# A change to a kernel

A Trainium2 kernel in Tile for eight cores. Each change is traced through the code before it is run; then its result is given, and at the end why.

## The inputs

From the reference program:

~~~python
D_MODEL = 1024
BATCH = 1
SEQ = 1024
DEPTH = 1
D_MIX = D_MODEL
D_CONV = D_MIX // 2
CONV_GROUPS = 8
D_GLA = D_MIX - D_CONV
GLA_HEADS = 4
HEAD_V = D_GLA // GLA_HEADS
HEAD_K = HEAD_V // 2
D_GLA_K = GLA_HEADS * HEAD_K
GATE_RANK = 16
GATE_NORMALIZER = 16.0
CHUNK = 64
D_FF = 2816
CONV_WIDTH = 3
EPS = 1e-6
SPLIT_SIZES = (D_CONV, D_CONV, D_CONV,
               D_GLA_K, D_GLA_K, D_GLA, D_GLA,
               GATE_RANK, GATE_RANK)
D_IN = sum(SPLIT_SIZES)
kernel_name = "hybrid_shortconv_gla_convffn_encoder"
_drawn_inputs = setup_float32
def setup_float32(seed: int = 0) -> dict:
    key = jax.random.key(0)
    ks = jax.random.split(key, 20)
    f32 = jnp.float32
    nrm = lambda k, shape, scale: jax.random.normal(k, shape, f32) * scale
    gain = lambda k, shape: 1.0 + 0.05 * jax.random.normal(k, shape, f32)
    return {
        "x": jax.random.normal(ks[0], (BATCH, SEQ, D_MODEL), f32),
        "norm_mix_pre": gain(ks[1], (DEPTH, D_MODEL)),
        "norm_mix_post": gain(ks[2], (DEPTH, D_MODEL)),
        "norm_ffn_pre": gain(ks[3], (DEPTH, D_MODEL)),
        "norm_ffn_post": gain(ks[4], (DEPTH, D_MODEL)),
        "w_in": nrm(ks[5], (DEPTH, D_MODEL, D_IN), D_MODEL ** -0.5),
        "conv_a": nrm(ks[6], (DEPTH, CONV_WIDTH, D_CONV), CONV_WIDTH ** -0.5),
        "gate_up_fwd": nrm(ks[7], (DEPTH, GATE_RANK, D_GLA_K), GATE_RANK ** -0.5),
        "gate_bias_fwd": nrm(ks[8], (DEPTH, D_GLA_K), 0.1),
        "gate_up_bwd": nrm(ks[9], (DEPTH, GATE_RANK, D_GLA_K), GATE_RANK ** -0.5),
        "gate_bias_bwd": nrm(ks[10], (DEPTH, D_GLA_K), 0.1),
        "gla_head_norm": gain(ks[11], (DEPTH, HEAD_V)),
        "w_out": nrm(ks[12], (DEPTH, D_MIX, D_MODEL), D_MIX ** -0.5),
        "w_up": nrm(ks[13], (DEPTH, D_MODEL, 2 * D_FF), D_MODEL ** -0.5),
        "conv_ffn": nrm(ks[14], (DEPTH, CONV_WIDTH, 2 * D_FF), CONV_WIDTH ** -0.5),
        "w_down": nrm(ks[15], (DEPTH, D_FF, D_MODEL), D_FF ** -0.5),
    }
def setup_float32(seed=0):
    import zlib
    import numpy as np
    out = dict(_drawn_inputs(seed))
    spreads = {}
    factors = {'gate_bias_fwd': 4.621, 'gate_bias_bwd': 4.306}
    for name, (base, spread) in spreads.items():
        noise = np.random.default_rng([zlib.crc32(name.encode()), seed]).standard_normal(out[name].shape)
        drawn = base * np.exp(spread * noise) if base else spread * noise
        out[name] = jnp.asarray(drawn.astype(out[name].dtype))
    for name, factor in factors.items():
        out[name] = (out[name] * factor).astype(out[name].dtype)
    return out
def setup_inputs():
    return {k: jnp.asarray(v).astype(jnp.bfloat16) for k, v in setup_float32(0).items()}
~~~

## The kernel

This version passes the check below. Parts that the changes do not touch are left out, as marked.

~~~python
import math
import concourse.bass as bass
from concourse import mybir
from concourse.libnrt import (
    TRN2_NUM_CORES_PER_NODE,
    PhysicalAddress,
    get_dma_mask_from_physical,
    logical_to_physical_core_id,
)
from concourse.kernels.custom_comms.operand import DstId, remote_transfer
BF = mybir.dt.bfloat16
F32 = mybir.dt.float32
ACT = mybir.ActivationFunctionType
OP = mybir.AluOpType
ET = mybir.EngineType
P = 128
T = 1024
D = 1024
KT = 8
DFF = 2816
HF = DFF // 2
NF = HF // P
EPS = 1e-6
OWN = 130
OWX = 132
def input_shard_spec():
    return {
        "gate_up_fwd": (None, None, ("core_a", "core_b")),
        "gate_up_bwd": (None, None, ("core_a", "core_b")),
        "gate_bias_fwd": (None, ("core_a", "core_b")),
        "gate_bias_bwd": (None, ("core_a", "core_b")),
    }
class Peers:
    def __init__(self, arm):
        self.r = arm.logical % 8
        self.base = arm.logical - self.r
        self.par = arm.node_id_4 & 1
        self.me = arm.pa.phys
    def phys(self, r):
        return logical_to_physical_core_id(self.base + r, self.par, trn_type="TRN2")
    def mask(self, r):
        return get_dma_mask_from_physical(self.me, self.phys(r))
    def mask_from(self, a, b):
        return get_dma_mask_from_physical(self.phys(a), self.phys(b))
    def send(self, r, mask, sem, src, dst):
        pa = PhysicalAddress.from_phys(self.phys(r))
        return remote_transfer(
            dst_ids=[DstId(rid=pa.rid, pnc=pa.pnc)],
            dma_engine_mask=mask,
            remote_sem=sem.sem,
            src=src,
            dst=dst,
        )
    def spread(self, n=2):
        taken, masks = 0, {}
        order = sorted(range(8), key=lambda d: bin(self.mask(d)).count("1"))
        for d in order:
            free = self.mask(d) & ~taken
            mine = [e for e in range(16) if free >> e & 1][:n]
            assert len(mine) == n
            masks[d] = sum(1 << e for e in mine)
            taken |= masks[d]
        return masks
def kernel(tc, ins, outs):
    nc = tc.nc
# ... lines 66 to 76 left out
    with contextlib.ExitStack() as st:
# ... lines 78 to 84 left out
        def ps(shape, dt=F32):
            return psum.tile(shape, dt, tag="ps", name="ps")
        mst = contextlib.ExitStack()
        mix = mst.enter_context(tc.sbuf_pool(name="mix", bufs=1))
        def after(inst, other):
            tc.add_manual_dep(
                inst.ins, other.ins.name,
                mybir.DependencyInfo(mybir.DependencyClass.Sync, mybir.DependencyReason.DATA),
                reason="bounded prefetch",
            )
        xts = [mix.tile([P, D], BF, tag="xt", bufs=8, name="xt") for _ in range(8)]
        xw = act.tile([P, D], BF, name="xw")
        prowA = const.tile([10, P], BF, name="prowA")
        wr = mix.tile([P, KT, 224], BF, tag="wr", name="wr")
        w_in_k = w_in.rearrange("(k p) c -> p k c", p=P)
        for i in range(8):
            nc.sync.dma_start(out=xts[i][:], in_=x[i * P:(i + 1) * P, :])
            if i == 0:
                nc.sync.dma_start(out=prowA[0:8, :], in_=ins["norm_mix_pre"][0].rearrange("(k p) -> k p", p=P))
            if i == 1:
                nc.sync.dma_start(out=wr[:, :, 0:64], in_=w_in_k[:, :, bass.ds(pid * 64 + 2048, 64)])
                nc.sync.dma_start(out=wr[:, :, 64:96], in_=w_in_k[:, :, 3072:3104])
        nc.sync.dma_start(out=wr[:, :, 160:224], in_=w_in_k[:, :, bass.ds(head * 64 + 1792, 64)])
        nc.sync.dma_start(out=wr[:, :, 96:160], in_=w_in_k[:, :, bass.ds(head * 64 + 1536, 64)])
        nc.sync.dma_start(out=xw[:], in_=x[bass.ds(pid * P, P), :])
        nc.scalar.preload_act_table_set("natural_log_exp_and_others")
        warm = mix.tile([P, D], BF, tag="junk", bufs=1, name="junk")
        nc.vector.memset(warm[:], 0.0)
        wps = ps([P, 512])
        for _ in range(4):
            nc.tensor.matmul(wps[:], warm[:, 0:P], warm[:, 0:512], start=True, stop=True)
        ident = const.tile([P, P], BF, name="ident")
        nc.gpsimd.memset(ident[:], 1.0)
        nc.gpsimd.affine_select(
            out=ident[:], in_=ident[:], pattern=[[1, P]], compare_op=OP.is_equal,
            fill=0.0, base=0, channel_multiplier=-1,
        )
        prow = const.tile([102, P], BF, name="prow")
        gup = const.tile([32, P], BF, name="gup")
        nc.gpsimd.memset(gup[:], 0.0)
        gp = nc.gpsimd
        gp.dma_start(out=prowA[8:9, 0:64], in_=ins["gate_bias_fwd"][0:1, :])
        gp.dma_start(out=prowA[8:9, 64:128], in_=ins["gate_bias_bwd"][0:1, :])
        gp.dma_start(out=gup[0:16, 0:64], in_=ins["gate_up_fwd"][0])
        gp.dma_start(out=gup[16:32, 64:128], in_=ins["gate_up_bwd"][0])
        gp.dma_start(out=prowA[9:10, :], in_=ins["gla_head_norm"][0:1, :])
        w2 = wts.tile([P, KT, 2048], BF, tag="wbig", name="w2")
        cf = ins["conv_ffn"][0]
        rows = [
            (66, 78, ins["conv_a"][0].rearrange("t (k p) -> (t k) p", p=P)),
            (78, 86, ins["norm_mix_post"][0].rearrange("(k p) -> k p", p=P)),
            (86, 94, ins["norm_ffn_pre"][0].rearrange("(k p) -> k p", p=P)),
            (94, 102, ins["norm_ffn_post"][0].rearrange("(k p) -> k p", p=P)),
        ]
        for t in range(3):
            rows.append((11 * t, 11 + 11 * t, cf[t, bass.ds(u * HF, HF)].rearrange("(k p) -> k p", p=P)))
            rows.append((33 + 11 * t, 44 + 11 * t, cf[t, bass.ds(u * HF + DFF, HF)].rearrange("(k p) -> k p", p=P)))
        for c0, s0 in ((0, 512), (512, 1024), (1024, 0), (1536, 2560)):
            for hh in range(2):
                nc.sync.dma_start(
                    out=w2[:, :, c0 + 256 * hh:c0 + 256 * hh + 256],
                    in_=w_in_k[:, :, s0 + 256 * hh:s0 + 256 * hh + 256],
                )
                for a, b, src in rows[:2]:
                    nc.sync.dma_start(out=prow[a:b, :], in_=src)
                rows = rows[2:]
        dgp = const.tile([P, KT, P], BF, name="dgp")
        wo = wts.tile([P, KT, D], BF, tag="wmid", name="wo")
        wo_v = w_out.rearrange("(k p) c -> p k c", p=P)
        pieces = []
        for k2 in range(8):
            pieces.append(nc.sync.dma_start(out=wo[:, k2:k2 + 1, :], in_=wo_v[:, k2:k2 + 1, :]))
        wug = wts.tile([P, KT, HF], BF, name="wug")
        wuv = wts.tile([P, KT, HF], BF, name="wuv")
        w_up_k = w_up.rearrange("(k p) c -> p k c", p=P)
        def bounded(inst, n=3):
            after(inst, pieces[-n])
            pieces.append(inst)
        held = []
        for c0 in range(0, HF, 256):
            n = min(256, HF - c0)
            for wt, o0 in ((wug, 0), (wuv, DFF)):
                d_ = nc.sync.dma_start(out=wt[:, :, c0:c0 + n], in_=w_up_k[:, :, bass.ds(u * HF + (o0 + c0), n)])
                bounded(d_)
                if len(pieces) == 9:
                    held.append(d_)
        ones_d = const.tile([P, P], BF, name="ones_d")
        nc.vector.memset(ones_d[:], 1.0 / D)
        ones_e = const.tile([P, P], BF, name="ones_e")
        nc.vector.memset(ones_e[:], 1.0 / P)
        sgn = const.tile([P, 2], F32, name="sgn")
        nc.vector.memset(sgn[0:64, 0:1], 1.0 / 16)
        nc.vector.memset(sgn[64:128, 0:1], -1.0 / 16)
        nc.vector.memset(sgn[0:64, 1:2], -1.0 / 16)
        nc.vector.memset(sgn[64:128, 1:2], 1.0 / 16)
        epsc = const.tile([P, 1], F32, name="epsc")
        nc.vector.memset(epsc[:], EPS)
        mhalf = const.tile([P, 2], F32, name="mhalf")
        nc.vector.memset(mhalf[:], -0.5)
        lnq = const.tile([P, 1], F32, name="lnq")
        nc.vector.memset(lnq[:], math.log(0.125))
        g_pre_t = const.tile([P, 8], F32, name="g_pre_t")
        g_pre = g_pre_t[:]
        pB = const.tile([P, 2], F32, name="pB")
        bias = pB[:, 0:1]
        hnorm = pB[:, 1:2]
        def gpre():
            ptp = ps([P, 8], BF)
            nc.tensor.transpose(ptp[:], prowA[0:8, :], ident[0:8, 0:8])
            nc.vector.tensor_copy(g_pre_t[:], ptp[:])
        def biases():
            ptb = ps([P, 10], BF)
            nc.tensor.transpose(ptb[:], prowA[:], ident[0:10, 0:10])
            nc.vector.tensor_copy(pB[:], ptb[:, 8:10])
        def rsqrt(dst, src, eps, tmp=None):
            t_ = dst if tmp is None else tmp
            nc.scalar.activation(t_, src, ACT.Ln, bias=epsc[:] if eps else 0.0)
            nc.scalar.activation(dst, t_, ACT.Exp, scale=-0.5)
        o_got = act.tile([P, 4, OWN], BF, name="o_got")
        h2 = act.tile([P, KT, OWN], BF, name="h2")
        g_got = act.tile([P, NF, P], BF, name="g_got")
# ... lines 206 to 210 left out
        def arms():
            return tc.SwitchCoreId([ET.Pool], n=TRN2_NUM_CORES_PER_NODE)
        wa = wts.tile([P, KT, 224], BF, name="wa")
        def wv():
            nc.vector.tensor_tensor(
                wa[:, :, 0:96], wr[:, :, 0:96], g_pre.unsqueeze(2).broadcast_to([P, KT, 96]), OP.mult)
        def wqk():
            nc.gpsimd.tensor_tensor(
                wa[:, :, 96:224], wr[:, :, 96:224], g_pre.unsqueeze(2).broadcast_to([P, KT, 128]), OP.mult)
        dup = const.tile([P, 2, 2, 64], BF, name="dup")
        for a in range(2):
            nc.gpsimd.tensor_copy(dup[:, a, :, :], ident[:, 64 * a:64 * a + 64].unsqueeze(1).broadcast_to([P, 2, 64]))
        xT = act.tile([P, KT, T + 4], BF, tag="xT", name="xT")
        nc.vector.memset(xT[:, :, 0:2], 0.0)
        nc.vector.memset(xT[:, :, T + 2:T + 4], 0.0)
        ms = const.tile([P, 9], F32, name="ms")
        rs = const.tile([P, 9], F32, name="rs")
        rs2 = const.tile([P, 8], F32, name="rs2")
        vtok = mix.tile([P, 8, 64], BF, name="vtok")
        lrT = mix.tile([32, T + 1], BF, name="lrT")
        nc.vector.memset(lrT[:, 0:1], 0.0)
        X = mix.tile([P, T], F32, name="X")
        Xc = X[:].rearrange("p (c t) -> p c t", t=P)
        q_in = mix.tile([P, T], BF, name="q_in")
        k_in = mix.tile([P, T], BF, name="k_in")
        ktok = mix.tile([P, 8, P], BF, name="ktok")
        lnx = const.tile([P, 9], F32, name="lnx")
# ... lines 238 to 242 left out
        def stats(i, eng=nc.scalar):
            src = xts[i] if i < 8 else xw
            vec = eng is nc.vector
            junk = mix.tile([P, D], BF, tag="junkv" if vec and i < 8 else "junk", bufs=1, name="junk")
            if vec:
                nc.vector.scalar_tensor_tensor(junk[:], src[:], 1.0 / D, src[:], OP.mult, OP.mult, accum_out=ms[:, i:i + 1])
            else:
                nc.scalar.activation(junk[:], src[:], ACT.Square, scale=1.0 / 32, accum_out=ms[:, i:i + 1])
        def roots(i, n=1):
            rsqrt(rs[:, i:i + n], ms[:, i:i + n], EPS, tmp=lnx[:, i:i + n])
        def rootp(i):
            nc.gpsimd.tensor_scalar(lnx[:, i:i + 2], ms[:, i:i + 2], EPS, 0.0, OP.add, OP.add)
            nc.gpsimd.tensor_tensor(rs[:, i:i + 2], lnx[:, i:i + 2], mhalf[:], OP.pow)
        def root2(i):
            nc.gpsimd.tensor_tensor(rs2[:, i:i + 2], rs[:, i:i + 2], rs[:, i:i + 2], OP.mult)
        def transp(i):
            xt = xts[i]
            tp = ps([P, KT, P], BF)
            for k in range(KT):
                nc.tensor.transpose(tp[:, k, :], xt[:, k * P:(k + 1) * P], ident[:])
            nc.vector.tensor_copy(xT[:, :, 2 + i * P:2 + (i + 1) * P], tp[:])
        def vlm(i):
            if i % 2 == 0:
                vt_ = ps([P, 192 + P])
                vls[i] = vls[i + 1] = vt_[:, 0:192].rearrange("p (a c) -> p a c", a=2)
                grs[i] = grs[i + 1] = vt_[:, 192:192 + P]
            vl = vls[i][:, i % 2, :]
            for k in range(KT):
                nc.tensor.matmul(vl, xT[:, k, 2 + i * P:2 + (i + 1) * P], wa[:, k, 0:96], start=k == 0, stop=k == KT - 1)
        def gram(i):
            for k in range(KT):
                xc = xT[:, k, 2 + i * P:2 + (i + 1) * P]
                nc.tensor.matmul(grs[i], xc, xc, start=k == 0, stop=k == KT - 1)
        def gdiag(i):
            gd = mix.tile([P, P], BF, tag="gd", bufs=2, name="gd")
            nc.vector.scalar_tensor_tensor(gd[:], grs[i], 1.0 / D, ident[:], OP.mult, OP.mult, accum_out=ms[:, i:i + 1])
        def lrt_(i):
            lrt = mix.tile([P, 32], BF, tag="lrt", bufs=3, name="lrt")
            nc.scalar.activation(lrt[:], vls[i][:, i % 2, 64:96], ACT.Copy, scale=rs[:, i:i + 1])
            lrts[i] = lrt
        def vt(i):
            nc.vector.tensor_tensor(
                vtok[:, i:i + 2, :], vls[i][:, :, 0:64], rs2[:, i:i + 2].unsqueeze(2).broadcast_to([P, 2, 64]), OP.mult)
        def lrm(i):
            hf = i // 4
            if i % 4 == 0:
                lrps[hf] = ps([32, 512], BF)
            nc.tensor.transpose(lrps[hf][:, (i % 4) * P:(i % 4 + 1) * P], lrts[i][:], ident[:])
            if i % 4 == 3:
                nc.scalar.copy(lrT[:, 1 + hf * 512:1 + (hf + 1) * 512], lrps[hf][:])
        kqp, kqs = [None] * 2, [None] * 2
        def kqm(hf, k0, k1):
            if k0 == 0:
                kqp[hf] = ps([P, 512])
            for k in range(k0, k1):
                nc.tensor.matmul(
                    kqp[hf][:], wa[:, k, 96:224],
                    xT[:, k, 2 + hf * 512:2 + (hf + 1) * 512], start=k == 0, stop=k == KT - 1)
        def kqc(hf):
            kqs[hf] = mix.tile([P, 512], BF, tag="kqs", bufs=2, name="kqs")
            nc.scalar.copy(kqs[hf][:], kqp[hf][:])
        def kqd(hf):
            for a in (1, 0):
                qk[2 * hf + a] = ps([P, 512])
                nc.tensor.matmul(qk[2 * hf + a][:], dup[:, a, :, :].rearrange("p d f -> p (d f)"), kqs[hf][:], start=True, stop=True)
        pres = [None] * 2
        eqk = [None] * 2
        def prem(hf):
            pre = ps([P, 512])
            nc.tensor.matmul(pre[0:64, :], gup[:, 0:64], lrT[:, 1 + hf * 512:513 + hf * 512], start=True, stop=True)
            nc.tensor.matmul(pre[64:128, :], gup[:, 64:128], lrT[:, hf * 512:512 + hf * 512], start=True, stop=True)
            pres[hf] = pre
        abs_, mns = [None] * 2, [None] * 2
        def gate_abs(hf):
            ab = mix.tile([P, 512], F32, tag="ab", bufs=2, name="ab")
            nc.scalar.activation(ab[:], pres[hf][:], ACT.Abs, bias=bias)
            abs_[hf] = ab
        def gate_ex(hf):
            nc.scalar.activation(abs_[hf][:], abs_[hf][:], ACT.Exp, scale=-1.0)
        def gate_ln(hf):
            nc.scalar.activation(abs_[hf][:], abs_[hf][:], ACT.Ln, bias=1.0)
        def gate_min(hf):
            mn = mix.tile([P, 512], F32, tag="mn", bufs=2, name="mn")
            nc.vector.tensor_scalar(mn[:], pres[hf][:], bias, 0.0, OP.add, OP.min)
            mns[hf] = mn
        def gate_scan(hf):
            sl = slice(hf * 512, (hf + 1) * 512)
            mn = mns[hf]
            nc.vector.tensor_tensor_scan(
                X[:, sl], mn[:], abs_[hf][:], 0.0 if hf == 0 else X[:, 511:512], OP.add, OP.subtract)
        def gate_dd(hf):
            dd = mns[hf][:].rearrange("p (c t) -> p c t", t=P)
            nc.vector.tensor_tensor(
                dd, Xc[:, 4 * hf:4 * hf + 4, :],
                Xc[:, 4 * hf:4 * hf + 4, 64:65].broadcast_to([P, 4, P]), OP.subtract,
            )
        eks, eqs = [None] * 2, [None] * 2
        def gate_ek(hf):
            eks[hf] = mix.tile([P, 512], BF, tag="ee", bufs=4, name="ek")
            nc.scalar.activation(eks[hf][:], mns[hf][:], ACT.Exp, scale=sgn[:, 1:2])
        def gate_eq(hf):
            eqs[hf] = mix.tile([P, 512], BF, tag="ee", bufs=4, name="eq")
            nc.scalar.activation(eqs[hf][:], mns[hf][:], ACT.Exp, scale=sgn[:, 0:1], bias=lnq[:])
        def kscaled(hf):
            sl = slice(hf * 512, (hf + 1) * 512)
            nc.vector.tensor_tensor(k_in[:, sl], qk[2 * hf + 1][:], eks[hf][:], OP.mult)
        def qscaled(hf):
            sl = slice(hf * 512, (hf + 1) * 512)
            nc.vector.tensor_tensor(q_in[:, sl], qk[2 * hf][:], eqs[hf][:], OP.mult)
        def ktm(hf):
            kt = ps([P, 4, P], BF)
            for c in range(4):
                nc.tensor.transpose(kt[:, c, :], k_in[:, (4 * hf + c) * P:(4 * hf + c + 1) * P], ident[:])
            nc.scalar.copy(ktok[:, 4 * hf:4 * hf + 4, :], kt[:])
        am = mix.tile([P, 2, 8, P], BF, tag="wr", name="am")
        scs = {}
        def scm(hf, d):
            sc = ps([P, 4, P])
            for c in range(4):
                cs = slice((4 * hf + c) * P, (4 * hf + c + 1) * P)
                nc.tensor.matmul(sc[:, c, :], k_in[64 * d:64 * d + 64, cs], q_in[64 * d:64 * d + 64, cs], start=True, stop=True)
            scs[hf, d] = sc
        def amc(hf, d):
            dst = am[:, d, 4 * hf:4 * hf + 4, :]
            if d == 0 or hf == 0:
                nc.scalar.copy(dst, scs[hf, d][:])
            else:
                nc.vector.tensor_copy(dst, scs[hf, d][:])
            sg = 1 if d == 0 else -1
            nc.gpsimd.affine_select(
                out=dst, in_=dst, pattern=[[0, 4], [sg, P]], compare_op=OP.is_ge,
                fill=0.0, base=0, channel_multiplier=-sg,
            )
        hO = act.tile([P, KT, OWX], BF, name="hO")
        xo = act.tile([P, KT, OWX], BF, name="xo")
        ms0 = const.tile([P, OWN], F32, name="ms0")
        emr = const.tile([P, OWN], BF, name="emr")
        rown = const.tile([P, OWX], F32, name="rown")
        def own_x():
            nc.gpsimd.tensor_copy(xo[:], xT[:, :, bass.ds(pid * P, OWX)])
            sq = mix.tile([P, KT, OWX], BF, tag="junk", bufs=1, name="junk")
            nc.vector.tensor_tensor(sq[:], xo[:], xo[:], OP.mult)
            nc.gpsimd.tensor_tensor(hO[:], xo[:], g_pre.unsqueeze(2).broadcast_to([P, KT, OWX]), OP.mult)
            return sq
        def own_ms(sq):
            msp = ps([P, OWX])
            for k in range(KT):
                nc.tensor.matmul(msp[:], ones_d[:], sq[:, k, :], start=k == 0, stop=k == KT - 1)
            return msp
        def own_ln(msp):
            nc.scalar.activation(rown[:], msp[:], ACT.Ln, bias=epsc[:])
        def own_exp(msp):
            nc.scalar.activation(rown[:], rown[:], ACT.Exp, scale=-0.5)
            nc.scalar.activation(ms0[:], msp[:, 1:131], ACT.Identity, bias=epsc[:])
        def own_scale():
            nc.gpsimd.tensor_tensor(hO[:], hO[:], rown[:].unsqueeze(1).broadcast_to([P, KT, OWX]), OP.mult)
            nc.gpsimd.tensor_scalar(emr[:], ms0[:], EPS, 0.0, OP.mult, OP.add)
        arg = const.tile([P, 2, 8], F32, name="arg")
        fac = const.tile([P, 2, 8], F32, name="fac")
        dec = const.tile([P, 8], F32, name="dec")
        kvs = mix.tile([P, 8, 64], F32, tag="ab", bufs=2, name="ab")
        sp = mix.tile([P, 8, 64], BF, name="sp")
        osb = mix.tile([P, 8, OWN], BF, tag="junkv", bufs=1, name="junk")[0:64, :, :]
        def args():
            nc.gpsimd.tensor_tensor(arg[0:64, 0, 1:8], Xc[0:64, 1:8, 64], Xc[0:64, 0:7, 127], OP.subtract)
            nc.gpsimd.tensor_tensor(arg[64:128, 0, 0:7], Xc[64:128, 0:7, 64], Xc[64:128, 1:8, 0], OP.subtract)
            nc.gpsimd.tensor_tensor(arg[0:64, 1, :], Xc[0:64, :, 127], Xc[0:64, :, 64], OP.subtract)
            nc.gpsimd.tensor_tensor(arg[64:128, 1, ::-1], Xc[64:128, :, 0], Xc[64:128, :, 64], OP.subtract)
        def facs():
            nc.scalar.activation(fac[:], arg[:], ACT.Exp, scale=sgn[:, 0:1])
        def decs():
            nc.gpsimd.tensor_tensor(dec[0:64, :], fac[0:64, 0, :], fac[0:64, 1, :], OP.mult)
            nc.gpsimd.tensor_tensor(dec[64:128, :], fac[64:128, 0, ::-1], fac[64:128, 1, :], OP.mult)
        kvh = []
        def kvm(hf):
            if hf == 0:
                kvh.append(ps([P, 8, 64]))
            kv = kvh[0]
            for c in range(4 * hf, 4 * hf + 4):
                nc.tensor.matmul(kv[0:64, c, :], ktok[:, c, 0:64], vtok[:, c, :], start=True, stop=True)
                nc.tensor.matmul(kv[64:128, 7 - c, :], ktok[:, c, 64:128], vtok[:, c, :], start=True, stop=True)
        def states(fills):
            kv = kvh[0]
            nc.vector.tensor_tensor(kvs[:], kv[:], fac[:, 1, :].unsqueeze(2).broadcast_to([P, 8, 64]), OP.mult)
            for n in range(1, 7):
                nc.vector.scalar_tensor_tensor(kvs[:, n, :], kvs[:, n - 1, :], dec[:, n:n + 1], kvs[:, n, :], OP.mult, OP.add)
                if n < 5:
                    spc(n - 1)
                fills[n]()
            nc.vector.tensor_tensor(
                sp[0:64, 5:8, :], kvs[0:64, 4:7, :], fac[0:64, 0, 5:8].unsqueeze(2).broadcast_to([64, 3, 64]), OP.mult)
            nc.vector.tensor_tensor(
                sp[64:128, 0:3, :], kvs[64:128, 6:3:-1, :], fac[64:128, 0, 0:3].unsqueeze(2).broadcast_to([64, 3, 64]), OP.mult)
        def spc(n):
            nc.scalar.mul(sp[0:64, n + 1, :], kvs[0:64, n, :], fac[0:64, 0, n + 1:n + 2])
            nc.scalar.mul(sp[64:128, 6 - n, :], kvs[64:128, n, :], fac[64:128, 0, 6 - n:7 - n])
        ops_ = [None] * 2
        def om(hf):
            op = ps([64, 4, P])
            for c in range(4):
                cc_ = 4 * hf + c
                nc.tensor.matmul(op[:, c, :], vtok[:, cc_, :], am[:, 0, cc_, :], start=c == 0, stop=False, skip_group_check=True)
                nc.tensor.matmul(op[:, c, :], vtok[:, cc_, :], am[:, 1, cc_, :], start=False, stop=False, skip_group_check=True)
            ops_[hf] = op
        def oi(hf):
            op = ops_[hf]
            for c in range(4):
                cc_ = 4 * hf + c
                cs = slice(cc_ * P, (cc_ + 1) * P)
                nc.tensor.matmul(op[:, c, :], sp[:, cc_, :], q_in[:, cs], start=False, stop=True, skip_group_check=True)
        def oc(hf):
            op, oth = ops_[hf], ops_[1 - hf]
            if hf == 0:
                cp = nc.scalar.copy
                cp(osb[0:64, 0:4, 1:129], op[:])
                cp(osb[0:64, 1:4, 0], op[:, 0:3, 127])
                cp(osb[0:64, 0:3, 129], op[:, 1:4, 0])
                cp(osb[0:64, 3, 129:130], oth[:, 0, 0:1])
            else:
                cp = nc.vector.tensor_copy
                cp(osb[0:64, 4:8, 1:129], op[:])
                cp(osb[0:64, 5:8, 0], op[:, 0:3, 127])
                cp(osb[0:64, 4:7, 129], op[:, 1:4, 0])
                return cp(osb[0:64, 4, 0:1], oth[:, 3, 127:128])
        yT = act.tile([P, KT, OWN], BF, name="yT")
        cv = act.tile([P, 4, 3, OWX], BF, name="cv")
        mcv = act.tile([P, 4, OWX], BF, name="mcv")
        dg = act.tile([P, 3, 4, P], BF, name="dg")
        sgo = act.tile([P, 4, OWN], BF, name="sgo")
        pT = const.tile([P, 102], F32, name="pT")
        pgs = [None] * 2
        egs = [None] * 2
        def params():
            ptp2 = ps([P, 102], BF)
            nc.tensor.transpose(ptp2[:], prow[:], ident[0:102, 0:102])
            nc.vector.tensor_copy(pT[:], ptp2[:])
        def convm(j):
            pj = ps([P, 3, OWX])
            for a in range(3):
                c0 = 512 * a + j * P
                for k in range(KT):
                    nc.tensor.matmul(pj[:, a, :], w2[:, k, c0:c0 + P], hO[:, k, :], start=k == 0, stop=k == KT - 1)
            nc.scalar.copy(cv[:, j, :, :], pj[:])
            nc.gpsimd.tensor_tensor(mcv[:, j, :], cv[:, j, 0, :], cv[:, j, 1, :], OP.mult)
        def diag(j, n):
            for t in range(3):
                nc.gpsimd.tensor_tensor(
                    dg[:, t, j:j + n, :], ident[:].unsqueeze(1).broadcast_to([P, n, P]),
                    pT[:, 66 + 4 * t + j:66 + 4 * t + j + n].unsqueeze(2).broadcast_to([P, n, P]), OP.mult)
        def convt(j, n):
            yp = ps([P, n, OWN])
            for jj in range(n):
                for t in range(3):
                    nc.tensor.matmul(yp[:, jj, :], dg[:, t, j + jj, :], mcv[:, j + jj, t:t + OWN], start=t == 0, stop=t == 2)
            nc.vector.tensor_tensor(yT[:, j:j + n, :], yp[:], cv[:, j:j + n, 2, 1:131], OP.mult)
        def gom(j2):
            pg = ps([P, 2, OWN])
            for jj in range(2):
                c0 = 1536 + (2 * j2 + jj) * P
                for k in range(KT):
                    nc.tensor.matmul(pg[:, jj, :], w2[:, k, c0:c0 + P], hO[:, k, 1:131], start=k == 0, stop=k == KT - 1)
            pgs[j2] = pg
        def goa(j2):
            eg = work.tile([P, 2, OWN], F32, tag="eg", bufs=2, name="eg")
            nc.scalar.activation(eg[:], pgs[j2][:], ACT.Abs)
            nc.scalar.activation(eg[:], eg[:], ACT.Exp, scale=-1.0)
            nc.scalar.activation(eg[:], eg[:], ACT.Ln, bias=1.0)
            egs[j2] = eg
        def gob(j2):
            eg, pg = egs[j2], pgs[j2]
            nc.vector.scalar_tensor_tensor(eg[:], pg[:], 0.0, eg[:], OP.min, OP.subtract)
            nc.scalar.activation(eg[:], eg[:], ACT.Exp)
        def goc(j2):
            nc.vector.scalar_tensor_tensor(sgo[:, 2 * j2:2 * j2 + 2, :], egs[j2][:], hnorm, pgs[j2][:], OP.mult, OP.mult)
        def warmup(n):
            wt_ = ps([P, 512])
            for _ in range(n):
                nc.tensor.matmul(wt_[:], ident[:], w2[:, 0, 0:512], start=True, stop=True)
        V, A = nc.vector, nc.scalar
        with tc.manual_schedule(engines={ET.PE, ET.Activation, ET.DVE, ET.Pool}):
            nc.gpsimd.memset(arg[:], 0.0)
            nc.gpsimd.memset(sp[:], 0.0)
            nc.gpsimd.memset(osb[0:64, 0, 0:1], 0.0)
            nc.gpsimd.memset(osb[0:64, 7, OWN - 1:OWN], 0.0)
            transp(0)
            gpre()
# ... lines 529 to 552 left out
            wqk()
            vt(0)
            transp(5)
            vlm(4)
# ... lines 557 to 562 left out
            gdiag(5)
            vt(2)
            lrm(2)
            lrm(3)
            roots(4, 2)
            transp(7)
            vlm(6)
            biases()
            prem(0)
            lrt_(4)
            lrt_(5)
            kqm(0, 0, 2)
            roots(6, 2)
            vlm(7)
            root2(4)
            sq = own_x()
            root2(6)
            lrm(4)
            lrm(5)
            gate_abs(0)
            kqm(0, 2, 4)
            lrt_(6)
            lrt_(7)
            gate_ex(0)
            gate_min(0)
            lrm(6)
            lrm(7)
            msp = own_ms(sq)
            own_ln(msp)
            gate_ln(0)
            gate_scan(0)
            kqm(0, 4, 6)
            prem(1)
            gate_abs(1)
            own_exp(msp)
            own_scale()
            gate_ex(1)
            kqm(0, 6, 8)
            kqm(1, 0, 8)
            gate_ln(1)
            gate_min(1)
            gate_dd(0)
            gate_scan(1)
            kqc(0)
            gate_ek(0)
            kqc(1)
            gate_eq(0)
            kqd(0)
            kqd(1)
            gate_dd(1)
            args()
            facs()
            gate_ek(1)
            gate_eq(1)
            decs()
            kscaled(0)
            vt(4)
            vt(6)
            kscaled(1)
            qscaled(0)
            qscaled(1)
            params()
            gom(0)
            gom(1)
            ktm(0)
            ktm(1)
            scm(0, 0)
            scm(0, 1)
            kvm(0)
            kvm(1)
            amc(0, 0)
            amc(0, 1)
            scm(1, 0)
            scm(1, 1)
            g_post, g_ffn = pT[:, 78:86], pT[:, 86:94]
            ones_x = const.tile([P, KT, P], BF, name="ones_x")
            ones_z = const.tile([P, KT, P], BF, name="ones_z")
            gpf = const.tile([P, KT], F32, name="gpf")
            xog = act.tile([P, KT, OWN], BF, name="xog")
            side = []
            for m in range(KT):
                side.append((ones_x[:, m, :], ones_d[:], g_post[:, m:m + 1], 2.0))
                side.append((ones_z[:, m, :], ones_d[:], g_post[:, m:m + 1], g_post[:, m:m + 1]))
            def fill(n, eng=nc.vector):
                for _ in range(min(n, len(side))):
                    dst, src, a, b = side.pop(0)
                    eng.tensor_scalar(dst, src, a, b, OP.mult, OP.mult)
            def xogp(a, b):
                for m in range(a, b):
                    nc.gpsimd.tensor_scalar(xog[:, m, :], xo[:, m, 1:131], g_ffn[:, m:m + 1], 0.0, OP.mult, OP.add)
            nop = lambda: None
            states({1: lambda: amc(1, 0), 2: lambda: amc(1, 1), 3: nop, 4: nop, 5: nop, 6: nop})
            fill(8)
            nc.gpsimd.tensor_tensor(gpf[:], g_post, g_ffn, OP.mult)
            diag(0, 2)
            convm(0)
            om(0)
            om(1)
            goa(0)
            oi(0)
            oi(1)
            oc(0)
            oc_last = oc(1)
            after(held[0], oc_last)
            xogp(0, 2)
            for arm in arms():
                pe = Peers(arm)
                masks = pe.spread()
                hh, uu = pe.r // 2, pe.r % 2
                cc.remote_dma_fused([
                    pe.send(d, masks[d], s_o, osb[0:64, d, :], o_got[64 * uu:64 * uu + 64, hh, :]) for d in range(8)
                ])
            goa(1)
            convm(1)
            diag(2, 2)
            gob(0)
            gob(1)
            goc(0)
            goc(1)
            fill(8)
            convm(2)
            convt(0, 2)
            convm(3)
            zps = [ps([P, 3, OWN]) for _ in range(3)]
            grp = ((0, 3), (3, 3), (6, 2))
            def zm(g, ks):
                g0, gn = grp[g]
                for m in range(gn):
                    for k in ks:
                        nc.tensor.matmul(
                            zps[g][:, m, :], wo[:, k, (g0 + m) * P:(g0 + m + 1) * P], yT[:, k, :],
                            start=m == 0 and k == 0, stop=k == KT - 1, skip_group_check=True)
            cc.wait_inc(s_o, 16, acquire=[o_got[:]])
            osq = act.tile([P, 4, OWN], BF, name="osq")
            og = act.tile([P, 4, OWN], BF, name="og")
            rh = act.tile([P, 4, OWN], BF, name="rh")
            osq_i = nc.vector.tensor_tensor(osq[:], o_got[:], o_got[:], OP.mult)
            pms = []
            for j2 in range(2):
                pm = ps([P, 2, OWN])
                for jj in range(2):
                    nc.tensor.matmul(pm[:, jj, :], ones_e[:], osq[:, 2 * j2 + jj, :], start=True, stop=False)
                    nc.tensor.matmul(pm[:, jj, :], ones_e[:], emr[:], start=False, stop=True)
                pms.append(pm)
            convt(2, 1)
            nc.vector.tensor_tensor(og[:], o_got[:], sgo[:], OP.mult)
            for j2 in range(2):
                lt = work.tile([P, 2, OWN], F32, tag="eg", bufs=2, name="eg")
                rsqrt(rh[:, 2 * j2:2 * j2 + 2, :], pms[j2][:], 0.0, tmp=lt[:])
            for g in range(3):
                zm(g, (0, 1))
            convt(3, 1)
            for k in (2, 3):
                for g in range(3):
                    zm(g, (k,))
            for j2 in range(2):
                nc.vector.tensor_tensor(
                    yT[:, 4 + 2 * j2:6 + 2 * j2, :], og[:, 2 * j2:2 * j2 + 2, :], rh[:, 2 * j2:2 * j2 + 2, :], OP.mult)
            xogp(2, KT)
        mst.close()
        ffn = st.enter_context(tc.sbuf_pool(name="ffn", bufs=1, reuse_waits="tile"))
        zg = ffn.tile([P, KT, OWN], BF, name="zg")
        zf = ffn.tile([P, KT, OWN], BF, name="zf")
        zq = ffn.tile([P, KT, OWN], BF, name="zq")
        zb = ffn.tile([P, KT, OWN], BF, name="zb")
        xz = ffn.tile([P, NF * P], BF, tag="gb", name="gb")[:, 0:KT * OWN].rearrange("p (k t) -> p k t", k=KT)
        with tc.manual_schedule(engines={ET.PE, ET.Activation, ET.DVE, ET.Pool}):
            s1, s2, s3 = ps([P, OWN]), ps([P, OWN]), ps([P, OWN])
            sums = {1: (s1, zq, lambda m: ones_d[:]), 2: (s2, xz, lambda m: ones_x[:, m, :]), 3: (s3, zq, lambda m: ones_z[:, m, :])}
            def sm(a, g):
                dst, src, w_ = sums[a]
                g0, gn = grp[g]
                for m in range(g0, g0 + gn):
                    nc.tensor.matmul(dst[:], w_(m), src[:, m, :], start=m == 0, stop=m == KT - 1)
            for g, (g0, gn) in enumerate(grp):
                zm(g, (4, 5, 6, 7))
                gs = slice(g0, g0 + gn)
                if g == 2:
                    nc.scalar.activation(zq[:, gs, :], zps[g][:, 0:gn, :], ACT.Square)
                nc.scalar.copy(zb[:, gs, :], zps[g][:, 0:gn, :])
                if g < 2:
                    nc.vector.tensor_tensor(zq[:, gs, :], zb[:, gs, :], zb[:, gs, :], OP.mult)
                nc.vector.tensor_tensor(xz[:, gs, :], zb[:, gs, :], xo[:, gs, 1:131], OP.mult)
                nc.gpsimd.tensor_tensor(zf[:, gs, :], zb[:, gs, :], gpf[:, gs].unsqueeze(2).broadcast_to([P, gn, OWN]), OP.mult)
            for g in range(3):
                sm(1, g)
            for g in range(3):
# ... lines 750 to 752 left out
            dz = const.tile([P, OWN], F32, name="dz")
            dzb = const.tile([P, OWN], BF, name="dzb")
            lnz = const.tile([P, OWN], F32, name="lnz")
            rzb = const.tile([P, OWN], BF, name="rzb")
            s0 = const.tile([P, OWN], F32, name="s0")
            nc.scalar.activation(lnz[:], s1[:], ACT.Ln, bias=epsc[:])
            nc.scalar.activation(dzb[:], lnz[:], ACT.Exp, scale=0.5)
            nc.scalar.activation(dz[:], lnz[:], ACT.Exp, scale=0.5)
            nc.vector.scalar_tensor_tensor(s0[:], s1[:], EPS, ms0[:], OP.add, OP.mult)
            nc.vector.tensor_tensor(s0[:], s0[:], s3[:], OP.add)
            s4 = const.tile([P, OWN], F32, name="s4")
            xs = ffn.tile([P, NF * P], BF, tag="ga", name="ga")[:, 0:KT * OWN].rearrange("p (k t) -> p k t", k=KT)
            def zstep(eng, a, b, add):
                if add:
                    eng.tensor_tensor(zf[:, a:b, :], zf[:, a:b, :], xs[:, a:b, :], OP.add)
                else:
                    eng.tensor_tensor(xs[:, a:b, :], xog[:, a:b, :], dzb[:].unsqueeze(1).broadcast_to([P, b - a, OWN]), OP.mult)
            zstep(nc.gpsimd, 0, 2, False)
# ... lines 771 to 773 left out
            zstep(nc.vector, 2, 5, True)
            nc.vector.tensor_tensor(s0[:], s0[:], s4[:], OP.add)
            rx = const.tile([P, OWN], BF, name="rx")
            lnr = const.tile([P, OWN], F32, name="lnr")
            rsqrt(rx[:], s0[:], 0.0, tmp=lnr[:])
            nc.scalar.activation(rzb[:], lnz[:], ACT.Exp, scale=-0.5)
            warmup(6)
            zstep(nc.vector, 5, 8, True)
            h2o = ffn.tile([P, KT, OWN], BF, name="h2o")
# ... lines 783 to 793 left out
        x2 = ffn.tile([P, KT, P], BF, name="x2")
        x2t = ffn.tile([P, D], BF, name="x2t")
        all_a = ffn.tile([P, 4, D], BF, name="all_a")
        all_b = ffn.tile([P, 4, D], BF, name="all_b")
# ... lines 798 to 801 left out
        wda = wts.tile([P, 16, D], BF, tag="wbig", name="wda")
        wdb = wts.tile([P, 6, D], BF, tag="wmid", name="wdb")
        def wd(k):
            return wda[:, k, :] if k < 16 else wdb[:, k - 16, :]
        for k in range(2 * NF):
            first = u * HF + k * P if k < NF else HF - u * HF + (k - NF) * P
            d_ = nc.sync.dma_start(out=wd(k), in_=w_down[bass.ds(first, P), :])
            bounded(d_, 4)
            if k == 0:
                after(d_, zg_last)
        g_own = ffn.tile([P, NF * P], BF, tag="ga", name="ga")[:].rearrange("p (k t) -> p k t", k=NF)
        g_oth = ffn.tile([P, NF * P], BF, tag="gb", name="gb")[:].rearrange("p (k t) -> p k t", k=NF)
        ups = {}
        def up_own(i, half):
            wt = (wug, wuv)[half]
            up = ps([P, 2, OWN])
            for k in range(KT):
                nc.tensor.matmul(up[:, 0, :], wt[:, k, i * P:(i + 1) * P], h2o[:, k, :], start=k == 0, stop=k == KT - 1, skip_group_check=True)
            ups[i, half] = up
        def up_peer(i, half):
            wt = (wug, wuv)[half]
            up = ups[i, half]
            for k in range(KT):
                nc.tensor.matmul(up[:, 1, :], wt[:, k, i * P:(i + 1) * P], h2[:, k, :], start=k == 0, stop=k == KT - 1, skip_group_check=True)
# ... lines 826 to 832 left out
        for m in range(KT):
            nc.tensor.transpose(xp[:, m * P:(m + 1) * P], x2[:, m, :], ident[:])
        nc.vector.tensor_tensor(x2t[:], xp[:], xw[:], OP.add)
        for i in range(NF):
            us = []
            for half in range(2):
# ... lines 839 to 844 left out
                cu = ffn.tile([P, 2, P], F32, tag="cu%d" % half, bufs=2, name="cu")
                nc.scalar.activation(cu[:], up[:, :, 1:129], ACT.Copy, scale=w[1])
                if half == 1 and i < 8:
                    cw = ffn.tile([P, 2, P], BF, tag="cw", bufs=2, name="cw")
                    nc.scalar.activation(cw[:], up[:, :, 0:128], ACT.Copy, scale=w[0])
                else:
                    cw = None
                    nc.vector.scalar_tensor_tensor(cu[:], up[:, :, 0:128], w[0], cu[:], OP.mult, OP.add)
                nc.vector.scalar_tensor_tensor(cu[:], up[:, :, 2:130], w[2], cu[:], OP.mult, OP.add)
                us.append(cu)
            if cw is not None:
                nc.gpsimd.tensor_tensor(us[1][:], us[1][:], cw[:], OP.add)
            sg_ = ffn.tile([P, 2, P], F32, tag="sg", bufs=2, name="sg")
            silu_last = nc.scalar.activation(sg_[:], us[0][:], ACT.Silu)
            pool_ = nc.vector if i == NF - 1 else nc.gpsimd
            g_last = pool_.tensor_tensor(g_oth[:, i, :], sg_[:, 1, :], us[1][:, 1, :], OP.mult)
            pool_.tensor_tensor(g_own[:, i, :], sg_[:, 0, :], us[1][:, 0, :], OP.mult)
# ... lines 862 to 877 left out
        r2 = const.tile([P, 2], F32, name="r2")
        fin = ffn.tile([P, D], BF, name="fin")
        yb = ffn.tile([P, 2, KT, 64], BF, name="yb")
        ysq = ffn.tile([P, 2, KT, 64], BF, name="ysq")
        yr = ffn.tile([P, 512], BF, name="yr")
        alls = (all_a, all_b)
        def down(h, k0, k1):
            for k in range(k0, k1):
                src = (g_own[:, k, 64 * h:64 * h + 64] if k < NF else g_got[:, k - NF, 64 * h:64 * h + 64])
                for m in range(KT):
                    nc.tensor.matmul(
                        y2[h][m // 4][:, m % 4, :], wd(k)[:, m * P:(m + 1) * P], src,
                        start=k == 0 and m % 4 == 0, stop=k == 2 * NF - 1, skip_group_check=True)
        def evac(h):
            nc.vector.tensor_copy(yb[:, h, 0:4, :], y2[h][0][:])
            nc.scalar.activation(ysq[:, h, 4:8, :], y2[h][1][:], ACT.Square)
            nc.vector.tensor_copy(yb[:, h, 4:8, :], y2[h][1][:])
            nc.scalar.activation(ysq[:, h, 0:4, :], y2[h][0][:], ACT.Square)
        def turn(h):
            rows = slice(64 * h, 64 * h + 64)
            st[h] = ps([P, 1])
            tpp[h] = [ps([P, 512]) for _ in range(2)]
            for m in range(4):
                nc.tensor.matmul(tpp[h][0][rows, m * P:(m + 1) * P], yb[:, h, m, :], dgp[:, m, :], start=True, stop=True)
            for m in (4, 5, 6, 7, 0, 1, 2, 3):
                nc.tensor.matmul(st[h][rows, :], ysq[:, h, m, :], ones_d[:, 0:1], start=m == 4, stop=m == 3)
            for m in range(4, KT):
                nc.tensor.matmul(tpp[h][1][rows, (m - 4) * P:(m - 3) * P], yb[:, h, m, :], dgp[:, m, :], start=True, stop=True)
        def last(h):
            rows = slice(64 * h, 64 * h + 64)
            rsqrt1_ = r2[rows, 0:1]
            nc.scalar.activation(r2[rows, 1:2], st[h][rows, :], ACT.Ln, bias=epsc[rows, :])
            nc.scalar.activation(rsqrt1_, r2[rows, 1:2], ACT.Exp, scale=-0.5)
            nc.scalar.activation(yr[rows, :], tpp[h][1][rows, :], ACT.Copy, scale=rsqrt1_)
            nc.vector.scalar_tensor_tensor(fin[rows, 0:512], tpp[h][0][rows, :], rsqrt1_, x2t[rows, 0:512], OP.mult, OP.add)
            nc.vector.tensor_tensor(fin[rows, 512:1024], yr[rows, :], x2t[rows, 512:1024], OP.add)
        def give(h):
            rows = slice(64 * h, 64 * h + 64)
            for arm in arms():
                pe = Peers(arm)
                if pe.r != 0:
                    q = pe.r % 2
                    cc.remote_dma_fused([
                        pe.send(0, pe.mask(0), s_f[2 * h + q], fin[rows, :], alls[h][64 * q:64 * q + 64, pe.r // 2, :])
                    ])
                elif h == 0:
                    cc.wait_entry_barrier(synchronizes=[])
        ov = out.rearrange("(j q h t) f -> h q t j f", j=4, q=2, h=2)
        def store(h):
            nc.sync.dma_start(out=ov[h, 0, :, 0, :], in_=fin[64 * h:64 * h + 64, :])
            for q in range(2):
                for arm in arms():
                    pe = Peers(arm)
                    if pe.r == 0:
                        n = sum(bin(pe.mask_from(a, 0)).count("1") for a in range(q, 8, 2) if a)
                        cc.wait_inc(s_f[2 * h + q], n, acquire=[alls[h][64 * q:64 * q + 64, :, :]])
                j0 = 1 - q
                nc.sync.dma_start(out=ov[h, q, :, j0:4, :], in_=alls[h][64 * q:64 * q + 64, j0:4, :])
        with tc.manual_schedule(engines={ET.PE, ET.Activation, ET.DVE}):
            down(0, 0, NF)
# ... lines 938 to 952 left out
~~~

## The check

Each version is built for the chip and then run in the instruction-level simulator with its race detector on. The run must end, and the outputs must be finite and agree with the reference within bounds. A version can fail by a data race, a semaphore race, a deadlock, NaN or inf, wrong values, a read of memory that it has not written, or a refusal by the build. The simulator fills memory that was never written with NaN and refuses most reads of bytes that still belong to an earlier tile. Tile gives a tile its slot at its first write; tiles of one tag take their slots in the order in which the code first writes them, while other ready work may be reordered; a deadlock over slots is found when the kernel is built.

## Change 1, to the kernel above

~~~diff
--- before.py
+++ after.py
@@ -139,15 +139,11 @@
         for t in range(3):
             rows.append((11 * t, 11 + 11 * t, cf[t, bass.ds(u * HF, HF)].rearrange("(k p) -> k p", p=P)))
             rows.append((33 + 11 * t, 44 + 11 * t, cf[t, bass.ds(u * HF + DFF, HF)].rearrange("(k p) -> k p", p=P)))
-        for c0, s0 in ((0, 512), (512, 1024), (1024, 0), (1536, 2560)):
-            for hh in range(2):
-                nc.sync.dma_start(
-                    out=w2[:, :, c0 + 256 * hh:c0 + 256 * hh + 256],
-                    in_=w_in_k[:, :, s0 + 256 * hh:s0 + 256 * hh + 256],
-                )
-                for a, b, src in rows[:2]:
-                    nc.sync.dma_start(out=prow[a:b, :], in_=src)
-                rows = rows[2:]
+        for c0, s0 in ((1536, 2560), (1792, 2816), (0, 512), (512, 1024), (1024, 0), (256, 768), (768, 1280), (1280, 256)):
+            nc.sync.dma_start(out=w2[:, :, c0:c0 + 256], in_=w_in_k[:, :, s0:s0 + 256])
+            for a, b, src in rows[:2]:
+                nc.sync.dma_start(out=prow[a:b, :], in_=src)
+            rows = rows[2:]
         dgp = const.tile([P, KT, P], BF, name="dgp")
         wo = wts.tile([P, KT, D], BF, tag="wmid", name="wo")
         wo_v = w_out.rearrange("(k p) c -> p k c", p=P)
@@ -393,6 +389,7 @@
             nc.scalar.activation(rown[:], msp[:], ACT.Ln, bias=epsc[:])
         def own_exp(msp):
             nc.scalar.activation(rown[:], rown[:], ACT.Exp, scale=-0.5)
+        def own_m(msp):
             nc.scalar.activation(ms0[:], msp[:, 1:131], ACT.Identity, bias=epsc[:])
         def own_scale():
             nc.gpsimd.tensor_tensor(hO[:], hO[:], rown[:].unsqueeze(1).broadcast_to([P, KT, OWX]), OP.mult)
@@ -451,19 +448,16 @@
                 cs = slice(cc_ * P, (cc_ + 1) * P)
                 nc.tensor.matmul(op[:, c, :], sp[:, cc_, :], q_in[:, cs], start=False, stop=True, skip_group_check=True)
         def oc(hf):
-            op, oth = ops_[hf], ops_[1 - hf]
+            op = ops_[hf]
             if hf == 0:
                 cp = nc.scalar.copy
                 cp(osb[0:64, 0:4, 1:129], op[:])
-                cp(osb[0:64, 1:4, 0], op[:, 0:3, 127])
-                cp(osb[0:64, 0:3, 129], op[:, 1:4, 0])
-                cp(osb[0:64, 3, 129:130], oth[:, 0, 0:1])
-            else:
-                cp = nc.vector.tensor_copy
-                cp(osb[0:64, 4:8, 1:129], op[:])
-                cp(osb[0:64, 5:8, 0], op[:, 0:3, 127])
-                cp(osb[0:64, 4:7, 129], op[:, 1:4, 0])
-                return cp(osb[0:64, 4, 0:1], oth[:, 3, 127:128])
+                cp(osb[0:64, 1:5, 0], op[:, :, 127])
+                return cp(osb[0:64, 0:3, 129], op[:, 1:4, 0])
+            cp = nc.vector.tensor_copy
+            cp(osb[0:64, 4:8, 1:129], op[:])
+            cp(osb[0:64, 5:8, 0], op[:, 0:3, 127])
+            return cp(osb[0:64, 3:7, 129], op[:, :, 0])
         yT = act.tile([P, KT, OWN], BF, name="yT")
         cv = act.tile([P, 4, 3, OWX], BF, name="cv")
         mcv = act.tile([P, 4, OWX], BF, name="mcv")
@@ -588,18 +582,18 @@
             lrm(6)
             lrm(7)
             msp = own_ms(sq)
-            own_ln(msp)
             gate_ln(0)
             gate_scan(0)
-            kqm(0, 4, 6)
             prem(1)
             gate_abs(1)
+            own_ln(msp)
+            kqm(0, 4, 8)
+            gate_ex(1)
             own_exp(msp)
             own_scale()
-            gate_ex(1)
-            kqm(0, 6, 8)
             kqm(1, 0, 8)
             gate_ln(1)
+            own_m(msp)
             gate_min(1)
             gate_dd(0)
             gate_scan(1)
@@ -611,21 +605,21 @@
             kqd(1)
             gate_dd(1)
             args()
-            facs()
             gate_ek(1)
             gate_eq(1)
+            facs()
             decs()
             kscaled(0)
             vt(4)
-            vt(6)
             kscaled(1)
             qscaled(0)
+            vt(6)
             qscaled(1)
-            params()
             gom(0)
             gom(1)
             ktm(0)
             ktm(1)
+            params()
             scm(0, 0)
             scm(0, 1)
             kvm(0)
@@ -656,6 +650,7 @@
             nc.gpsimd.tensor_tensor(gpf[:], g_post, g_ffn, OP.mult)
             diag(0, 2)
             convm(0)
+            convm(1)
             om(0)
             om(1)
             goa(0)
@@ -664,7 +659,6 @@
             oc(0)
             oc_last = oc(1)
             after(held[0], oc_last)
-            xogp(0, 2)
             for arm in arms():
                 pe = Peers(arm)
                 masks = pe.spread()
@@ -673,7 +667,6 @@
                     pe.send(d, masks[d], s_o, osb[0:64, d, :], o_got[64 * uu:64 * uu + 64, hh, :]) for d in range(8)
                 ])
             goa(1)
-            convm(1)
             diag(2, 2)
             gob(0)
             gob(1)
@@ -718,7 +711,7 @@
             for j2 in range(2):
                 nc.vector.tensor_tensor(
                     yT[:, 4 + 2 * j2:6 + 2 * j2, :], og[:, 2 * j2:2 * j2 + 2, :], rh[:, 2 * j2:2 * j2 + 2, :], OP.mult)
-            xogp(2, KT)
+            xogp(0, KT)
         mst.close()
         ffn = st.enter_context(tc.sbuf_pool(name="ffn", bufs=1, reuse_waits="tile"))
         zg = ffn.tile([P, KT, OWN], BF, name="zg")
~~~

### Trace

1. The hunks in order.
 - The `w2` load loop becomes eight column loads of 256 in a new order, with `prow` rows interleaved.
 - The `ms0` activation leaves `own_exp` and becomes `own_m`.
 - `oc` is reshaped: halo columns 0 and 129 of `osb` now come from one PSUM tile per half, and `oth` is gone.
 - In the schedule, `own_ln` moves after `gate_abs(1)`, `kqm(0, 4, 6)` and `kqm(0, 6, 8)` merge, and `own_exp` and `own_scale` follow `gate_ex(1)`. `own_m(msp)` follows `gate_ln(1)`.
 - `facs`, `vt(6)` and `params` move later.
 - `convm(1)` moves before `om(0)`.
 - `xogp(0, 2)` is dropped and the last call becomes `xogp(0, KT)`.

2. `w2` loads. Does every column still get the right source? The old pairs give 0..511 from 512, 512..1023 from 1024, 1024..1535 from 0, and 1536..2047 from 2560. The new pairs are 1536 from 2560, 1792 from 2816, 0 from 512, 512 from 1024, 1024 from 0, 256 from 768, 768 from 1280, and 1280 from 256. Each is 256 wide. Together they cover 0..2047 once, with the same offsets (256-512=768-512 past source 512, and likewise for the others).

3. `prow` rows. The list holds 4 + 6 = 10 entries. Eight trips remove two each: trips 1 to 5 load all ten, and trips 6 to 8 find an empty list. Rows 0..101 are all written, so the transpose of `prow[:]` has its source.

4. `own_m`, definitions first. After the change `own_exp` holds only `nc.scalar.activation(rown[:], rown[:], ACT.Exp, scale=-0.5)`. The only printed write of `ms0` is `nc.scalar.activation(ms0[:], msp[:, 1:131], ACT.Identity, bias=epsc[:])`, now in `own_m`. Who reads `ms0`? One reader is `nc.vector.scalar_tensor_tensor(s0[:], s1[:], EPS, ms0[:], OP.add, OP.mult)`, far later. The other is the second line of `own_scale`, which the diff leaves alone: `nc.gpsimd.tensor_scalar(emr[:], ms0[:], EPS, 0.0, OP.mult, OP.add)`.

5. Call order by hand: `own_ms(sq)`, `gate_ln(0)`, `gate_scan(0)`, `prem(1)`, `gate_abs(1)`, `own_ln(msp)`, `kqm(0, 4, 8)`, `gate_ex(1)`, `own_exp(msp)`, `own_scale()`, `kqm(1, 0, 8)`, `gate_ln(1)`, `own_m(msp)`. So `own_scale()` emits the Pool read of `ms0` two calls and one gate step before `own_m` emits the write. Could the dependency tracker turn the read into a wait for that write? Dependencies follow the access history in program order. At the read there is no earlier writer, so the later write can only become a write-after-read, which keeps it behind the Pool read. The manual schedule also covers Pool and Activation and keeps their order. Nothing makes the read follow the write.

6. Could `ms0` hold something at that point? It is `const.tile([P, OWN], F32, name="ms0")`, with its own name and so its own tag. No memset of it is printed. The omitted lines 529-552 and 557-562 lie between its creation and this read and cannot be seen. The printed lines give `own_m` as its sole writer. The 130 fp32 values on each of 128 partitions are unwritten when Pool reads them. With NaN fill, `emr` would be NaN, and `nc.tensor.matmul(pm[:, jj, :], ones_e[:], emr[:], start=False, stop=True)` would carry it into every head norm. The unwritten read comes before that spread.

7. The rest of `own_scale`: `rown` is written by `own_ln`, then `own_exp`, both before `own_scale()`. The `hO` scaling has its inputs. `msp` is now held until `own_m`. The tiles taken after it are `pre` of `prem(1)` and `kqp[1]`, and then the `qk` tiles. The Activation work ahead of `own_m` needs `pres[1]` but no `qk` tile, so no slot cycle forms there. The pool's `bufs` is in an omitted line.

8. `oc(0)`: `osb[0:64, 1:5, 0]` from `op[:, :, 127]` is 64 x 4 on both sides. Destinations 1..4 get the last token of chunks 0..3. The old code filled 1..3 here and filled 4 from `oth[:, 3, 127:128]`, which is the same value. `osb[0:64, 0:3, 129]` takes chunks 1..3.

9. `oc(1)`: `osb[0:64, 3:7, 129]` from `op[:, :, 0]` gives destinations 3..6 the first token of chunks 4..7. This matches the old 4..6 plus 3 from `oth`. Columns 0 of row 0 and 129 of row 7 are the memsets. Each PSUM tile now has a single reading engine, Activation or Vector, so the cross-engine reads of one bank have gone rather than been added. The Trainium skill's PSUM page calls even read against read in one bank and quadrant a collision. `oc_last` is still a returned instruction, so `after(held[0], oc_last)` has its argument.

10. `facs()` now follows `gate_eq(1)` and still precedes `decs()`. `arg` is written by `args()` before it. `vt(6)` needs `rs2[:, 6:8]` from `root2(6)`, called far earlier, and comes before `kvm(1)` reads `vtok`.

11. `params()` writes `pT`. The first printed readers are `fill`, the `gpf` product and `diag(0, 2)`, all later, and `hnorm` comes from `pB`. It still comes before each of them.

12. `convm(1)` before `om(0)`: it needs `w2` columns 128..255, 640..767 and 1152..1279, all loaded, and `hO`. Its `pj` is freed by one Activation copy into `cv`. The Activation work ahead of that copy is in `states` and `convm(0)` and needs nothing from `om`. `convt(0, 2)` comes later. That closes.

13. `xogp(0, KT)` writes all eight blocks of `xog`. The first printed reader is `zstep(nc.gpsimd, 0, 2, False)` after the pool change, so blocks 0 and 1 are written in time.

14. Weighing: the column map, the halo copies and the moved calls hold. The one fault is certain on any schedule that keeps the traced order: Pool computes `emr` from `ms0` before anything has written it. The forecast is that the check stops on a read of never-written memory. A NaN further on would be the same fault seen later, and a builder refusal over the slotless tile is a lesser possibility.

Verdict before the run: it reads memory that it has not written, or goes out of bounds (chance of passing: 3 in 100).

### Result

The version read memory that it had not written, or went out of bounds.

~~~text
concourse.bass_interp.WorkerFailure: Worker process crashed during simulation: 1 (exit code 1), 2 (exit code 1), 3 (exit code 1), 4 (exit code 1), 5 (exit code 1), 6 (exit code 1), 7 (exit code 1), 8 (exit code 1)
Worker 1 raised RuntimeError: Attempt to read data for sbuf tensor ms0_250 (id: 53) accessed memory that's uninitialized
(The other workers' errors are in this exception's `raised`, and on stderr.)
~~~

## Trying a fix

Steps 4 to 6 found this fault. The message's `ms0_250` is the tile `ms0`: `own_scale()` reads it on Pool for `emr` before `own_m(msp)` issues its first write, and worker 1 stops at that read of uninitialized memory. The `emr` line has to follow the write.

~~~diff
--- before.py
+++ after.py
@@ -392,7 +392,7 @@
         def own_m(msp):
             nc.scalar.activation(ms0[:], msp[:, 1:131], ACT.Identity, bias=epsc[:])
+            nc.gpsimd.tensor_scalar(emr[:], ms0[:], EPS, 0.0, OP.mult, OP.add)
         def own_scale():
             nc.gpsimd.tensor_tensor(hO[:], hO[:], rown[:].unsqueeze(1).broadcast_to([P, KT, OWX]), OP.mult)
-            nc.gpsimd.tensor_scalar(emr[:], ms0[:], EPS, 0.0, OP.mult, OP.add)
         arg = const.tile([P, 2, 8], F32, name="arg")
         fac = const.tile([P, 2, 8], F32, name="fac")
~~~

With `emr` computed inside `own_m`, right after the Activation write of `ms0`, Pool's read has an earlier writer and waits for it. `emr` is next read by the `pm` matmuls, far later, and Pool's following work, `args()`, already needs the scans. The late `own_m` stays. The remaining risk is a second fault that the first hid, such as one in the halo copies. Chance of passing: 88 in 100.

The patched version passed the check.

The run confirms that `emr` behind the write of `ms0` removes the unwritten read, and that `msp` held until `own_m` causes no slot deadlock with the halo copies and new call order in place; the patched version was not run on a chip. The patch cures the fault and gives up no part of the change. Its one cost in order is that Pool's later work, `args()` first among the printed calls, queues behind an `emr` line that now waits for the late write in `own_m`.

## Why change 1 failed

The rule that decides the case is the check's own: memory must be written before it is read, and a write that the code issues after a read cannot be that read's producer. Before the change `own_exp(msp)` wrote `ms0` and was called ahead of `own_scale()`, so the Pool read had its writer.

A chip would be harmed too (not run). The code makes Pool read whatever bytes sit in the `ms0` slot, and `emr` is the epsilon term that the second `pm` matmul adds to every head norm. `emr` is not recomputed in any printed line.

The trace in hindsight. The forecast was right. Step 5 decided it, by listing the calls and finding `own_scale()` ahead of `own_m(msp)`; step 6 added that no printed line writes `ms0` earlier. Step 5 is loose in one count: "two calls and one gate step before" should read that `kqm(1, 0, 8)` and `gate_ln(1)`, two calls in all, stand between them. Step 2's parenthesis "256-512=768-512" is false arithmetic: the source minus the destination is 768 - 256 = 512 for that load, as it is for 512 - 0, so the column map it defends still holds. Step 6 admitted that lines 529-552 and 557-562 are unseen; the message settles that they do not write all that Pool reads of `ms0`. Step 7 left the PSUM pool's `bufs` open. The patched version passed with `own_m` where the change put it, so holding `msp` that long causes no slot deadlock. The trace named no second fault, and the run showed none.

To carry over. When a change splits a helper and calls the new part later, list every reader of the tile that the moved line writes, including readers inside other helpers, and check that each is still called after it.
